# A change to a kernel

A Trainium2 kernel in raw Bass for eight cores. Each change is traced through the code before it is run; then its result is given, and at the end why.

## The inputs

From the reference program:

~~~python
D_MODEL = 1024
BATCH = 32
SEQ = 256
DEPTH = 2
DEC_BATCH = 8
DEC_SEQ = 4096
PAST_LEN = 256
GRID_W = 64
N_EVEN = (DEPTH + 1) // 2
N_ODD = DEPTH // 2
EPS = 1e-6
MLA_HEADS = 4
Q_LORA = 256
KV_LORA = 128
QK_NOPE = 128
QK_ROPE = 64
V_DIM = 128
MLA_WIDTH = MLA_HEADS * V_DIM
ROPE_THETA = 10000.0
Q_BLOCK = 128
POOL_WINDOWS = (2, 4, 8, 16)
POOL_GROUP = 128
POOL_WIDTH = len(POOL_WINDOWS) * POOL_GROUP
MIX_WIDTH_AB = MLA_WIDTH + POOL_WIDTH
SPLITS_AB = (Q_LORA, Q_LORA + KV_LORA, Q_LORA + KV_LORA + QK_ROPE,
             Q_LORA + KV_LORA + QK_ROPE + MLA_WIDTH,
             Q_LORA + KV_LORA + QK_ROPE + MLA_WIDTH + POOL_WIDTH)
IN_AB = Q_LORA + KV_LORA + QK_ROPE + MLA_WIDTH + 2 * POOL_WIDTH
CHUNK = 128
SGU_GROUPS = 4
C_WIDTH = D_MODEL
SGU_GROUP_DIM = C_WIDTH // SGU_GROUPS
IN_C = 3 * C_WIDTH
def setup_inputs(seed: int = 0) -> dict:
    key = jax.random.key(seed)
    ks = jax.random.split(key, 32)
    f32 = jnp.float32
    def nrm(k, shape, s=1.0):
        return jax.random.normal(k, shape, f32) * s
    def gain(k, shape):
        return 1.0 + 0.02 * jax.random.normal(k, shape, f32)
    D = D_MODEL
    return {
        "x_prompt": nrm(ks[0], (BATCH, SEQ, D)),
        "x_sample": nrm(ks[1], (DEC_BATCH, DEC_SEQ, D)),
        "cache_ckv": nrm(ks[2], (DEC_BATCH, N_EVEN, PAST_LEN, KV_LORA)),
        "cache_kpe": nrm(ks[3], (DEC_BATCH, N_EVEN, PAST_LEN, QK_ROPE)),
        "c": nrm(ks[4], (DEC_BATCH, D)),
        "c_ctx": nrm(ks[5], (D,)),
        "w_ada": nrm(ks[6], (DEPTH, D, 3 * D), 0.5 * D ** -0.5),
        "b_ada": nrm(ks[7], (DEPTH, 3 * D), 0.01),
        "norm_pre": gain(ks[8], (DEPTH, D)),
        "norm_post": gain(ks[9], (DEPTH, D)),
        "w_in_ap": nrm(ks[10], (N_EVEN, D, IN_AB), D ** -0.5),
        "q_norm": gain(ks[11], (N_EVEN, Q_LORA)),
        "w_uq": nrm(ks[12], (N_EVEN, Q_LORA, MLA_HEADS * (QK_NOPE + QK_ROPE)), Q_LORA ** -0.5),
        "kv_norm": gain(ks[13], (N_EVEN, KV_LORA)),
        "w_ukv": nrm(ks[14], (N_EVEN, KV_LORA, MLA_HEADS * (QK_NOPE + V_DIM)), KV_LORA ** -0.5),
        "w_pool": nrm(ks[15], (N_EVEN, len(POOL_WINDOWS), POOL_GROUP, POOL_GROUP), POOL_GROUP ** -0.5),
        "pool_scale": gain(ks[16], (N_EVEN, POOL_WIDTH)),
        "w_out_ap": nrm(ks[17], (N_EVEN, MIX_WIDTH_AB, D), MIX_WIDTH_AB ** -0.5),
        "w_in_c": nrm(ks[18], (N_ODD, D, IN_C), D ** -0.5),
        "sgu_ln_g": gain(ks[19], (N_ODD, C_WIDTH)),
        "sgu_ln_b": nrm(ks[20], (N_ODD, C_WIDTH), 0.01),
        "w_s": nrm(ks[21], (N_ODD, SGU_GROUPS, CHUNK, CHUNK), CHUNK ** -0.5),
        "b_s": gain(ks[22], (N_ODD, SGU_GROUPS, CHUNK)),
        "w_out_c": nrm(ks[23], (N_ODD, C_WIDTH, D), C_WIDTH ** -0.5),
    }
~~~

## The kernel

This version passes the check below. Parts that the changes do not touch are left out, as marked.

~~~python
import math
from contextlib import ExitStack
import numpy as np
import concourse.bass as bass
import concourse.mybir as mybir
from concourse.bass_utils import run_bass_kernel_spmd
F32 = mybir.dt.float32
BF16 = mybir.dt.bfloat16
AF = mybir.ActivationFunctionType
ALU = mybir.AluOpType
D = 1024
NCORES = 8
S_T = 4096
P_SEQ = 4
P_T = 256
PAST = 256
EPS = 1e-6
SM_SCALE = 192.0 ** -0.5
POOL_W = (2, 4, 8, 16)
QL0, KV0, KPE0, GA0, PI0, GB0 = 0, 256, 384, 448, 960, 1472
N_SB = S_T // 512
N_BLOCKS = N_SB + P_SEQ * P_T // 512
N_CACHED = (S_T + PAST) // 128
N_KEYS = N_CACHED + P_SEQ * P_T // 128
ARENA, ARENA_END = 16512, 229344
def block(b):
    sample = b < N_SB
    return dict(b=b, sample=sample, j=0 if sample else 1, key0=4 * b if sample else N_CACHED + 4 * (b - N_SB))
def make_plan():
# ... lines 30 to 33 left out
    def stage(k, adds=None, slot=False, **kw):
        if slot:
            sl = rot[0] % 4
            rot[0] += 1
            kw.update(sl=sl, sn=n["s%d" % sl])
            adds = dict(adds or {}, **{"s%d" % sl: 1})
        plan.append(dict(n, k=k, **kw))
        for name, by in (adds or {}).items():
            n[name] += by
        return plan[-1]
    def spots(k, last):
        return [(s["sl"], s["sn"] + 1) for s in plan if s["k"] == k][-last:]
    def norm1(b):
        stage("norm1", {"rs": 1, "sq": 4, "xn": 4}, **block(b))
    def trans1(b):
        for p in range(2):
            stage("trans1", {"t": 1}, slot=True, p=p, **block(b))
    def pooled(b, u_sl, sb_sl):
        for p in range(2):
            stage("pool", {"p": 1}, slot=True, p=p, u_sl=u_sl[2 * b:2 * b + 3], g_sl=sb_sl[2 * b:2 * b + 2], **block(b))
    stage("setup")
    rot[0] = 2
    stage("ada0", {"ada": 16}, slot=True)
    norm1(0)
    stage("ada0row", slot=True)
    stage("ada0fin", slot=True)
    trans1(0)
    u_sl, sb_sl = [], []
    for b in range(N_BLOCKS):
        B = block(b)
        stage("prefetch1", **B)
        t_sl = spots("trans1", 2)
        for p in range(2):
            stage("k", {"rs": 1, "sq": 4, "kd": 1}, slot=True, p=p, t_sl=t_sl, **B)
        if b == 0:
            stage("foldq", slot=True)
            for p in range(4):
                stage("foldu", slot=True, p=p)
        for p in range(2):
            stage("u", {"u": 1}, slot=True, p=p, fold_sl=spots("foldu", 4), **B)
        u_sl = spots("u", 2 * N_BLOCKS)
        if b + 1 < N_BLOCKS:
            norm1(b + 1)
        for p in range(2):
            stage("gate", {"g": 1}, slot=True, p=p, p_sl=(), **B)
        stage("qt", {"qt": 1}, slot=True, **B)
        if b == 0:
            stage("cache", slot=True)
# ... lines 82 to 97 left out
    def scores(f):
        if f < len(flat):
            i, u, jk = flat[f]
            sl = f % 2
            stage("s", {"s%d" % sl: 1}, i=i, jk=jk, sl=sl, sn=n["s%d" % sl], first=jk == 0 and u["hp"] == 0 and u["seq"] == 0,
                  **{k: u[k] for k in ("b", "sample", "hp", "seq", "key0")})
    def tail(f):
        for k, i, u, h, fin in later.pop(f, []):
            stage(k, {"m": 1}, i=i, h=h, **u)
            if fin:
                stage("store2", {"tail": 1}, **u)
                if u["b"] + 2 < N_BLOCKS:
                    stage("load2", **block(u["b"] + 2))
# ... lines 111 to 117 left out
        sl = f % 2
# ... lines 119 to 140 left out
    def out1(b, t):
        stage("a", {"rs": 1, "sq": 1, "a": 1}, slot=True, t=t, **block(b))
        return plan[-1]
    def out2(s):
        stage("a2", {"rs": 1, "sq": 1, "a2": 1}, psl=s["sl"], psn=s["sn"], prs=s["rs"], t=s["t"], **block(s["b"]))
        return plan[-1]
    def out3(s):
        stage("a3", {"a3": 1}, prs=s["rs"], t=s["t"], **block(s["b"]))
    def fin1(b, t):
        stage("d", {"rs": 1, "sq": 1, "d": 1}, slot=True, t=t, **block(b))
        return plan[-1]
    def fin2(s):
        stage("d2", {"d2": 1}, psl=s["sl"], psn=s["sn"], prs=s["rs"], t=s["t"], **block(s["b"]))
    def trans3(b):
        for p in range(2):
            stage("trans3", {"h": 1}, slot=True, p=p, **block(b))
    def vals(b, t):
        stage("v", {"rs": 1, "v": 1}, slot=True, t=t, t_sl=spots("trans3", 2), **block(b))
        return plan[-1]
    def vnorm(s):
        stage("vn", {"vn": 1}, prs=s["rs"], t=s["t"], pv=s["v"], **block(s["b"]))
    def ug(b, c):
        stage("ug", {"ug": 1}, slot=True, c=c, **block(b))
    def sv(b, c):
        stage("sv", {"sv": 1}, slot=True, c=c, **block(b))
# ... lines 166 to 231 left out
def build_program():
    nc = bass.Bass("TRN2", target_bir_lowering=False)
    def din(name, shape):
        return nc.dram_tensor(name, list(shape), F32, kind="ExternalInput").ap()
    def dout(name, shape):
        return nc.dram_tensor(name, list(shape), F32, kind="ExternalOutput").ap()
    xs = din("xs", [S_T, D])
    xp = din("xp", [P_SEQ * P_T, D])
    cckv = din("cckv", [PAST, 128])
    ckpe = din("ckpe", [PAST, 64])
    condT = din("condT", [128, 8, 2])
    w_ada0 = din("w_ada0", [D, 2 * D])
    w_ada1 = din("w_ada1", [32, 128, D])
    b_ada0 = din("b_ada0", [128, 2, 8])
    b_ada1 = din("b_ada1", [128, 4, 8])
    npre_c = din("npre_c", [128, 2, 8])
    npost_c = din("npost_c", [128, 2, 8])
    w_k = din("w_k", [D, 448])
    w_g = din("w_g", [D, D])
    w_piT = din("w_piT", [128, 4, D])
    w_pool = din("w_pool", [128, 4, 128])
    pscale = din("pscale", [1, 512])
    qnorm_c = din("qnorm_c", [128, 2])
    w_uqT = din("w_uqT", [128, 4, 256])
    w_ukT = din("w_ukT", [128, 4, 128])
    w_qpe = din("w_qpe", [128, 2, 4, 128])
    kvn = din("kvn", [1, 128])
# ... lines 259 to 261 left out
    ln_gc = din("ln_gc", [128, 8])
    ln_bc = din("ln_bc", [128, 8])
# ... lines 264 to 267 left out
    id2_d = din("id2", [128, 2])
# ... lines 269 to 275 left out
    q_d = nc.dram_tensor("q_d", [N_BLOCKS, 128, 6, 512], BF16, kind="Internal").ap()
    sa_d = nc.dram_tensor("sa_d", [N_BLOCKS, 128, 4, 512], F32, kind="Internal").ap()
    mix_d = nc.dram_tensor("mix_d", [N_BLOCKS, 128, 8, 512], BF16, kind="Internal").ap()
    gp_d = nc.dram_tensor("gp_d", [2, 2, D], F32, kind="Internal").ap()
    sc_d = nc.dram_tensor("sc_d", [2, D], F32, kind="Internal").ap()
    with ExitStack() as es:
        where = [ARENA]
        def at(name, shape, dt):
            size = int(np.prod(shape[1:])) * (4 if dt == F32 else 2)
            t = nc.alloc_sbuf_tensor_at("sb_" + name, list(shape), dt, offset=where[0])
            where[0] += -(-size // 32) * 32
            return t
# ... lines 288 to 290 left out
        kvn_bc = at("kvn_bc", [128, 128], F32)
        scT = at("scT", [128, 8, 2], F32)
        condc = at("condc", [128, 8, 2], F32)
        badac0 = at("badac0", [128, 2, 8], F32)
        badac1 = at("badac1", [128, 4, 8], F32)
        nprec = at("nprec", [128, 2, 8], F32)
        npostc = at("npostc", [128, 2, 8], F32)
        qnc = at("qnc", [128, 2], F32)
        lngc = at("lngc", [128, 8], F32)
        lnbc = at("lnbc", [128, 8], F32)
        mod0 = at("mod0", [128, 2, 8, 2], F32)
        mod1 = at("mod1", [128, 4, 8, 2], F32)
        Gc = [at("Gc%d" % l, [128, 8, 2], F32) for l in range(2)]
        Sc = [mod0[:, 0], mod1[:, 1]]
        gPc = at("gPc", [128, 2, 2, 8], F32)
        id2 = at("id2", [128, 2], F32)
        mhalf = at("mhalf", [128, 4], F32)
        ms = at("ms", [128, 8, 4], F32)
        epsd = at("epsd", [128, 8, 4], F32)
        rstd = at("rstd", [128, 8, 4], F32)
# ... lines 311 to 317 left out
        phase1 = where[0]
        x1 = at("x1", [128, 8, D], F32)
# ... lines 320 to 322 left out
        W_g = at("W_g", [128, 8, 1024], BF16)
        W_u = at("W_u", [128, 8, 512], BF16)
# ... lines 325 to 337 left out
        sa = at("sa", [128, 2, 4, 512], F32)
        sb = at("sb", [128, 4, 512], F32)
        where[0] = stage0
        ada_f = at("ada_f", [128, 8, D], F32)
        where[0] = stage0 + 36864
        temps = where[0]
        where[0] = phase1 + 40960
        ada_r = at("ada_r", [128, 2 * D], F32)
        where[0] = temps
        qb = at("qb", [128, 2, 6, 512], BF16)
        mixb = at("mixb", [128, 2, 4, 512], BF16)
# ... lines 349 to 351 left out
        end1 = where[0]
        where[0] = temps
        W_piT = at("W_piT", [128, 4, D], BF16)
        W_pool = at("W_pool", [128, 4, 128], BF16)
        W_uqT = at("W_uqT", [128, 4, 256], BF16)
        W_ukT = at("W_ukT", [128, 4, 128], BF16)
        psc_bc = at("psc_bc", [128, 512], F32)
        W_pef = at("W_pef", [128, 2, 4, 128], F32)
        where[0] = phase1
        q2 = at("q2", [128, 2, 6, 512], BF16)
        sa2 = at("sa2", [128, 2, 4, 512], F32)
        where[0] = phase1 + 32768
        PT = at("PT", [128, 2, D], BF16)
        where[0] = phase1 + 40960
# ... lines 366 to 377 left out
        where[0] = ARENA_END - 81920 - 4096
# ... lines 379 to 385 left out
        where[0] = early3
# ... lines 387 to 390 left out
        where[0] = base
# ... lines 392 to 409 left out
        SL = [es.enter_context(nc.psum_tensor("ps_%d" % i, [128, 1024], F32)) for i in range(4)]
# ... lines 411 to 414 left out
        def sem(name):
            return es.enter_context(nc.semaphore("s_" + name))
        full = [sem("full%d" % i) for i in range(4)]
        free = [sem("free%d" % i) for i in range(4)]
        full_o, free_o, full_m, free_m = sem("full_o"), sem("free_o"), sem("full_m"), sem("free_m")
        cond_in, small_in, pef_in, ident_in, foldq_in, foldu_in = sem("cond_in"), sem("small_in"), sem("pef_in"), sem("ident_in"), sem("foldq_in"), sem("foldu_in")
        wk_in, wga_in, wg_in, cache_in, wuv_in, ws_in = sem("wk_in"), sem("wga_in"), sem("wg_in"), sem("cache_in"), sem("wuv_in"), sem("ws_in")
        bands_in, w_out_in, w_inc_in, w_outc_in = sem("bands_in"), sem("w_out_in"), sem("w_inc_in"), sem("w_outc_in")
        ada_in = [sem("ada_in%d" % i) for i in range(8)]
        ada_done, sct_ok, mod0_ok = sem("ada_done"), sem("sct_ok"), sem("mod0_ok")
        x_in = [sem("x_in%d" % i) for i in range(2)]
        ropeT_in, ropeK_in = sem("ropeT_in"), sem("ropeK_in")
        sq_ok, rstd_ok, eps_ok, dve_step = sem("sq_ok"), sem("rstd_ok"), sem("eps_ok"), sem("dve_step")
# ... lines 428 to 433 left out
        scb_in, sc_out, adad_ok, gp_ok, gp_out = sem("scb_in"), sem("sc_out"), sem("adad_ok"), sem("gp_ok"), sem("gp_out")
# ... lines 435 to 442 left out
        w_g_v = w_g.rearrange("(k p) n -> p k n", p=128)
# ... lines 444 to 446 left out
        def rows(b, t0, nt, src, dst=False):
            r0 = b * 512 + t0 * 128 if b < N_SB else (b - N_SB) * 512 + t0 * 128
            ap = (xs if b < N_SB else xp) if src == "x" else (ys if b < N_SB else yp)
            return ap[r0:r0 + nt * 128, :].rearrange("(t p) c -> p t c", p=128)
        def key_tile(a, t):
            return (a["key0"] + t) * 128
        def O_acc(n_, width=129):
            return O_bank[n_ // 3][:, (n_ % 3) * 130:(n_ % 3) * 130 + width]
        def sync_program():
            e = nc.sync
            for a in plan:
                k = a["k"]
                if k == "setup":
                    e.dma_start(out=condc[:], in_=condT[:]).then_inc(cond_in, 16)
                elif k == "ada0":
                    for i in range(16):
                        if i == 8:
                            for dst, src in ((badac0, b_ada0), (badac1, b_ada1), (nprec, npre_c), (npostc, npost_c),
                                         (qnc, qnorm_c), (lngc, ln_gc), (lnbc, ln_bc), (id2, id2_d)):
                                e.dma_start(out=dst[:], in_=src[:]).then_inc(small_in, 16)
                            e.dma_start(out=kvn_bc[:], in_=kvn.partition_broadcast(128)).then_inc(small_in, 16)
                            for t in range(4):
                                e.dma_start(out=x1[:, t, :], in_=rows(0, t, 1, "x")[:, 0, :]).then_inc(x_in[0], 16)
                        if i >= 8:
                            e.wait_ge(ada_done, i - 7)
                        e.dma_start(out=ada_f[:, i % 8, :],
                                    in_=w_ada0[(i // 2) * 128:(i // 2 + 1) * 128, (i % 2) * D:(i % 2 + 1) * D]).then_inc(ada_in[i % 8], 16)
                    e.dma_start(out=W_pef[:], in_=w_qpe[:]).then_inc(pef_in, 16)
                    e.dma_start(out=psc_bc[:], in_=pscale.partition_broadcast(128)).then_inc(pef_in, 16)
                    e.dma_start(out=ropeK[:], in_=rope_k[0:512].rearrange("(t p) c -> p t c", p=128)).then_inc(ropeK_in, 16)
                    e.dma_start(out=ropeT[:], in_=rope_t[:, :, 0:512]).then_inc(ropeT_in, 16)
                    e.wait_ge(foldu_in, 32)
                    e.wait_ge(wga_in, 128)
                    for t in range(4):
                        e.dma_start(out=x1[:, 4 + t, :], in_=rows(1, t, 1, "x")[:, 0, :]).then_inc(x_in[1], 16)
                elif k == "prefetch1":
                    b = a["b"]
                    if b == 3:
                        for j in range(2):
                            e.dma_start(out=sc_d[j].rearrange("(c p) -> p c", p=128), in_=scT[:, :, j], allow_slow_non_contiguous=True).then_inc(sc_out, 16)
                    if b + 2 < N_BLOCKS:
                        e.wait_ge(xn_ok, 4 * (b + 1))
                        for t in range(4):
# ... lines 490 to 519 left out
                elif k == "end1":
                    for sl, v in a["p_sl"]:
                        e.wait_ge(free[sl], v)
                    b = N_BLOCKS - 1
                    e.dma_start(out=mix_d[b, :, 4:8, :], in_=mixb[:, b % 2]).then_inc(mixb_out[b % 2], 16)
                    e.wait_ge(sc_out, 32)
                    e.dma_start(out=bs_bc[:], in_=b_s.partition_broadcast(128)).then_inc(scb_in, 16)
                    for j in range(2):
                        e.dma_start(out=sc_bc[:, j, :], in_=sc_d[j:j + 1, :].partition_broadcast(128)).then_inc(scb_in, 16)
# ... lines 529 to 589 left out
        def tensor_program():
            e = nc.tensor
            def over_k(out, lhs, rhs, last):
                for kk in range(8):
                    ins = e.matmul(out, lhs(kk), rhs(kk), start=kk == 0, stop=kk == 7)
                if last is not None:
                    ins.then_inc(last)
            for a in plan:
                k = a["k"]
                if "sl" in a and k != "pv":
                    S, Sb, done = SL[a["sl"]], SLb[a["sl"]], full[a["sl"]]
                    if a["sn"]:
                        e.wait_ge(free[a["sl"]], a["sn"])
                if k == "ada0":
                    e.wait_ge(sct_ok, 1)
                    for i in range(16):
                        e.wait_ge(ada_in[i % 8], 16 * (i // 8 + 1))
                        for c in range(2):
                            ins = e.matmul(SL[2 + i % 2][0:2, c * 512:(c + 1) * 512], scT[:, i // 2, :],
                                           ada_f[:, i % 8, c * 512:(c + 1) * 512], start=i < 2, stop=i >= 14)
                        ins.then_inc(ada_done if i < 14 else full[2 + i % 2])
                elif k == "ada0fin":
                    for i in range(2):
                        e.wait_ge(free[2 + i], 1)
                    for i in range(16):
                        ins = e.matmul(S[:, 2 * i:2 * i + 2], ada_r[0:2, i * 128:(i + 1) * 128], id2[0:2, :], start=True, stop=True)
                    ins.then_inc(done)
                elif k == "foldq":
# ... lines 618 to 740 left out
                elif k == "pv":
# ... lines 742 to 744 left out
                    P_ = PT[:, a["sl"]]
# ... lines 746 to 826 left out
        def scalar_program():
            e = nc.scalar
            def square(out, src, scale, sq, col):
                if sq >= 2:
                    e.wait_ge(sq_ok, sq - 1)
                e.activation(out=out, in_=src, func=AF.Square, scale=scale, accum_out=col).then_inc(sq_ok)
            for a in plan:
                k = a["k"]
                r = a["rs"] % 8
                if k == "setup":
                    e.wait_ge(cond_in, 16)
                    e.activation(out=scT[:], in_=condc[:], func=AF.Silu).then_inc(sct_ok)
                elif k == "norm1":
                    p = a["b"] % 2
                    e.wait_ge(x_in[p], 64 * (a["b"] // 2 + 1))
                    for t in range(4):
                        square(junk1[:, (a["sq"] + t) % 2], x1[:, 4 * p + t, :], 1.0 / 32.0, a["sq"] + t, ms[:, r, t:t + 1])
                elif k == "ada0row":
                    e.wait_ge(full[2], 1)
                    e.activation(out=ada_r[0:2, 0:D], in_=SL[2][0:2, :], func=AF.Identity).then_inc(free[2])
                elif k == "trans1" and a["p"] == 0:
                    if a["b"] == 0:
                        e.wait_ge(mod0_ok, 1)
                    e.wait_ge(full[a["sl"]], a["sn"] + 1)
# ... lines 851 to 858 left out
                            s_ = a["sq"] + 2 * i + n_
                            square(junk1[:, s_ % 2, 0:w], SL[a["sl"]][:, i * 512 + c0:i * 512 + c0 + w], w ** -0.5, s_,
                                   ms[:, r, 2 * i + n_:2 * i + n_ + 1])
                elif k == "u":
                    e.wait_ge(full[a["sl"]], a["sn"] + 1)
                    u0 = (4 * a["b"] + 2 * a["p"]) % 12
                    e.activation(out=u_ring[:, u0:u0 + 2, :].rearrange("p t c -> p (t c)"), in_=SL[a["sl"]][:], func=AF.Identity).then_inc(free[a["sl"]])
# ... lines 866 to 914 left out
        def vector_program():
            e = nc.vector
            steps = [0]
            def step(ins):
                ins.then_inc(dve_step)
                steps[0] += 1
            def after_step():
                e.wait_ge(dve_step, steps[0])
            for a in plan:
                k = a["k"]
                if "sl" in a:
                    S, Sb, sl, sn = SL[a["sl"]], SLb[a["sl"]], a["sl"], a["sn"]
                if k == "setup":
                    e.memset(ckv_aug[:, :, 128:130], 1.0)
                    e.memset(ones[:], 1.0)
                elif k == "ada0row":
                    e.wait_ge(full[3], 1)
                    e.tensor_copy(out=ada_r[0:2, D:2 * D], in_=SL[3][0:2, :]).then_inc(free[3])
                elif k == "ada0fin":
                    e.wait_ge(small_in, 144)
                    e.wait_ge(full[sl], sn + 1)
                    src = S[:, 0:32].rearrange("p (a c j) -> p a c j", a=2, c=8)
                    for j in range(2):
                        ins = e.tensor_tensor(out=mod0[:, :, :, j], in0=src[:, :, :, j], in1=badac0[:], op=ALU.add)
                    ins.then_inc(free[sl])
                    e.wait_ge(free[sl], sn + 1)
                    for j in range(2):
                        ins = e.scalar_tensor_tensor(out=Gc[0][:, :, j], in0=mod0[:, 1, :, j], scalar=1.0, in1=nprec[:, 0, :],
                                                     op0=ALU.add, op1=ALU.mult)
                    ins.then_inc(mod0_ok)
                    e.wait_ge(mod0_ok, 1)
                elif k == "foldq":
                    e.wait_ge(pef_in, 32)
                    e.wait_ge(full[sl], sn + 1)
                    for m in range(2):
                        ins = e.tensor_scalar(out=W_q[:, m, 0:4, :].rearrange("p h c -> p (h c)"), in0=S[:, m * 512:(m + 1) * 512],
# ... lines 951 to 954 left out
                                              scalar1=qnc[:, m:m + 1], scalar2=None, op0=ALU.mult)
                        ins.then_inc(w_ok)
                    e.wait_ge(free[sl], sn + 1)
                elif k == "foldu":
                    e.wait_ge(pef_in, 32)
                    e.wait_ge(full[sl], sn + 1)
                    for i in range(2):
                        ins = e.tensor_tensor(out=W_u[:, 2 * a["p"] + i, :], in0=S[:, i * 512:(i + 1) * 512], in1=psc_bc[:], op=ALU.mult)
                    ins.then_inc(free[sl])
                elif k == "norm1":
                    p, r = a["b"] % 2, a["rs"]
                    e.wait_ge(rstd_ok, r + 1)
                    for t in range(4):
                        e.tensor_scalar(out=xn[:, t, :], in0=x1[:, 4 * p + t, :], scalar1=rstd[:, r % 8, t:t + 1], scalar2=None,
                                        op0=ALU.mult).then_inc(xn_ok)
                elif k == "trans1" and a["p"] == 1:
                    e.wait_ge(full[sl], sn + 1)
                    for c in range(4):
                        ins = e.tensor_scalar(out=hT[:, 4 + c, :], in0=Sb[:, c * 512:(c + 1) * 512], scalar1=Gc[0][:, 4 + c, a["j"]:a["j"] + 1],
                                              scalar2=Sc[0][:, 4 + c, a["j"]:a["j"] + 1], op0=ALU.mult, op1=ALU.add)
                    ins.then_inc(free[sl])
                elif k == "k":
# ... lines 977 to 990 left out
                    if sample:
                        if p == 0:
                            e.wait_ge(ropeK_in, 16 * (a["b"] + 1))
                        C, R = ropeK[:, 2 * p:2 * p + 2, 0:64], ropeK[:, 2 * p:2 * p + 2, 64:128]
# ... lines 995 to 1021 left out
                elif k == "pool":
# ... lines 1023 to 1025 left out
                        e.wait_ge(mixb_out[b % 2], 16 * (b // 2))
                    for sl2, v in a["g_sl"]:
                        e.wait_ge(free[sl2], v)
                    e.tensor_tensor(out=mixb[:, b % 2, 2 * p:2 * p + 2].rearrange("p t c -> p (t c)"), in0=S[:],
                                    in1=sb[:, 2 * p:2 * p + 2].rearrange("p t c -> p (t c)"), op=ALU.mult).then_inc(free[sl])
                elif k == "q" and a["p"] >= 2:
                    b, hp = a["b"], a["p"] - 2
                    dst = qb[:, b % 2, 4 + hp, :]
# ... lines 1034 to 1190 left out
        def gpsimd_program():
            e = nc.gpsimd
            def root(src, r, w):
                e.tensor_scalar(out=epsd[:, r % 8, 0:w], in0=src, scalar1=EPS, scalar2=None, op0=ALU.add).then_inc(eps_ok)
                e.wait_ge(eps_ok, r + 2)
                e.tensor_tensor(out=rstd[:, r % 8, 0:w], in0=epsd[:, r % 8, 0:w], in1=mhalf[:, 0:w], op=ALU.pow).then_inc(rstd_ok)
            for a in plan:
# ... lines 1198 to 1203 left out
                    for kk in range(8):
                        e.dma_start(out=W_k[:, kk, :], in_=w_k_v[:, kk, :]).then_inc(wk_in, 16)
                elif k == "ada0":
                    e.wait_ge(ada_done, 12)
                    e.dma_start(out=W_pool[:], in_=w_pool[:]).then_inc(foldu_in, 16)
                    e.dma_start(out=W_piT[:], in_=w_piT[:]).then_inc(foldu_in, 16)
                elif k == "norm1":
                    e.wait_ge(sq_ok, a["sq"] + 4)
                    root(ms[:, a["rs"] % 8, 0:4], a["rs"], 4)
                    if a["b"] == 0:
                        for kk in range(8):
                            e.dma_start(out=W_g[:, kk, 0:512], in_=w_g_v[:, kk, 0:512]).then_inc(wga_in, 16)
                        for kk in range(8):
                            e.dma_start(out=W_g[:, kk, 512:1024], in_=w_g_v[:, kk, 512:1024]).then_inc(wg_in, 16)
                        e.dma_start(out=ckv_aug[:, N_CACHED - 2:N_CACHED, 0:128], in_=cckv.rearrange("(t p) c -> p t c", p=128)).then_inc(cache_in, 16)
# ... lines 1219 to 1249 left out
def _host_constants():
    ident = np.eye(128, dtype=np.float32)
    T = 512
    bands = np.zeros((128, 4, 416), np.float32)
    t = np.arange(T)
    for g, w in enumerate(POOL_W):
        lo = np.clip(t - w // 2, 0, T)
        hi = np.clip(t + w - w // 2, 0, T)
        A = np.zeros((T, T), np.float64)
# ... lines 1259 to 1271 left out
    C = np.concatenate([np.cos(ar), np.cos(ar), np.cos(ac), np.cos(ac)], axis=1)
    S = np.concatenate([-np.sin(ar), np.sin(ar), -np.sin(ac), np.sin(ac)], axis=1)
# ... lines 1274 to 1276 left out
_NC_CACHE = {}
def make_in_maps(x_prompt, x_sample, cache_ckv, cache_kpe, c, c_ctx, w_ada, b_ada, norm_pre, norm_post,
# ... lines 1279 to 1289 left out
    wa = f(w_ada)
    ba = f(b_ada).reshape(2, 3, 8, 128)
    rest = ((0, 2), (1, 0), (1, 1), (1, 2))
    shared = dict(
        w_ada0=f(wa[0][:, 0:2 * D]),
        w_ada1=f(np.concatenate([wa[l][:, p * D:(p + 1) * D].T.reshape(8, 128, D) for l, p in rest])),
        b_ada0=f(ba[0, 0:2].transpose(2, 0, 1)),
        b_ada1=f(np.stack([ba[l, p] for l, p in rest]).transpose(2, 0, 1)),
        npre_c=f(f(norm_pre).reshape(2, 8, 128).transpose(2, 0, 1)),
        npost_c=f(f(norm_post).reshape(2, 8, 128).transpose(2, 0, 1)),
        w_k=f(w_in[:, QL0:GA0]),
        w_g=f(np.concatenate([w_in[:, GA0:PI0], w_in[:, GB0:GB0 + 512]], axis=1)),
        w_piT=f(w_in[:, PI0:GB0].reshape(D, 4, 128).transpose(2, 1, 0)),
        w_pool=f(f(w_pool)[0].transpose(1, 0, 2)),
        pscale=f(pool_scale)[0].reshape(1, 512),
        qnorm_c=f(f(q_norm)[0].reshape(2, 128).T),
        w_uqT=f(w_uq4[:, :, 0:128].transpose(2, 1, 0)),
        w_ukT=f(w_ukv4[:, :, 0:128].transpose(2, 1, 0)),
        w_qpe=f(w_qpe.reshape(2, 128, 4, 128).transpose(1, 0, 2, 3)),
        kvn=f(kv_norm)[0].reshape(1, 128),
# ... lines 1310 to 1312 left out
        ln_gc=f(f(sgu_ln_g)[0].reshape(8, 128).T),
        ln_bc=f(f(sgu_ln_b)[0].reshape(8, 128).T),
# ... lines 1315 to 1320 left out
    for core in range(ncores):
        cond = np.stack([c[core], c_ctx], axis=0)
        m = dict(shared)
        m["xs"] = x_sample[core]
        m["xp"] = f(x_prompt[core * p_seq:(core + 1) * p_seq].reshape(p_seq * P_T, D))
        m["cckv"] = cache_ckv[core, 0]
        m["ckpe"] = cache_kpe[core, 0]
        m["condT"] = f(cond.reshape(2, 8, 128).transpose(2, 1, 0))
        in_maps.append(m)
    return in_maps
def assemble(outs, ncores=NCORES, p_seq=P_SEQ):
    y_sample = np.stack([outs[i]["ys"] for i in range(ncores)], axis=0).astype(np.float32)
    y_prompt = np.concatenate([outs[i]["yp"].reshape(p_seq, P_T, D) for i in range(ncores)], axis=0).astype(np.float32)
    new_ckv = np.concatenate([outs[i]["nckv"].reshape(p_seq, 1, P_T, 128) for i in range(ncores)], axis=0).astype(np.float32)
    new_kpe = np.concatenate([outs[i]["nkpe"].reshape(p_seq, 1, P_T, 64) for i in range(ncores)], axis=0).astype(np.float32)
    return (y_prompt, y_sample, new_ckv, new_kpe)
def kernel(**inputs):
    in_maps = make_in_maps(**inputs)
    if "nc" not in _NC_CACHE:
        _NC_CACHE["nc"] = build_program()
    res = run_bass_kernel_spmd(_NC_CACHE["nc"], in_maps, core_ids=list(range(NCORES)))
    return assemble(res.results)
~~~

## The check

Each version is built for the chip and then run in the instruction-level simulator with its race detector on. The run must end, and the outputs must be finite and agree with the reference within bounds. A version can fail by a data race, a semaphore race, a deadlock, NaN or inf, wrong values, a read of memory that it has not written, or a refusal by the build. The simulator fills memory that was never written with NaN and refuses most reads of bytes that still belong to an earlier tile.

## Change 1, to the kernel above

~~~diff
--- before.py
+++ after.py
@@ -23,6 +23,7 @@
 N_CACHED = (S_T + PAST) // 128
 N_KEYS = N_CACHED + P_SEQ * P_T // 128
 ARENA, ARENA_END = 16512, 229344
+S_SLOTS = (1, 2)
 def block(b):
     sample = b < N_SB
     return dict(b=b, sample=sample, j=0 if sample else 1, key0=4 * b if sample else N_CACHED + 4 * (b - N_SB))
@@ -48,16 +49,20 @@
     def trans1(b):
         for p in range(2):
             stage("trans1", {"t": 1}, slot=True, p=p, **block(b))
+    def gates1(B):
+        for p in range(2):
+            stage("gate", {"g": 1}, slot=True, p=p, p_sl=(), **B)
     def pooled(b, u_sl, sb_sl):
         for p in range(2):
             stage("pool", {"p": 1}, slot=True, p=p, u_sl=u_sl[2 * b:2 * b + 3], g_sl=sb_sl[2 * b:2 * b + 2], **block(b))
     stage("setup")
     rot[0] = 2
-    stage("ada0", {"ada": 16}, slot=True)
+    stage("ada0", slot=True)
     norm1(0)
-    stage("ada0row", slot=True)
+    trans1(0)
     stage("ada0fin", slot=True)
-    trans1(0)
+    for sl, v in spots("trans1", 2):
+        stage("evac1", sl=sl, sn=v - 1, p=int((sl, v) == spots("trans1", 1)[0]), **block(0))
     u_sl, sb_sl = [], []
     for b in range(N_BLOCKS):
         B = block(b)
@@ -66,6 +71,7 @@
         for p in range(2):
             stage("k", {"rs": 1, "sq": 4, "kd": 1}, slot=True, p=p, t_sl=t_sl, **B)
         if b == 0:
+            gates1(B)
             stage("foldq", slot=True)
             for p in range(4):
                 stage("foldu", slot=True, p=p)
@@ -74,8 +80,8 @@
         u_sl = spots("u", 2 * N_BLOCKS)
         if b + 1 < N_BLOCKS:
             norm1(b + 1)
-        for p in range(2):
-            stage("gate", {"g": 1}, slot=True, p=p, p_sl=(), **B)
+        if b:
+            gates1(B)
         stage("qt", {"qt": 1}, slot=True, **B)
         if b == 0:
             stage("cache", slot=True)
@@ -240,7 +246,9 @@
     cckv = din("cckv", [PAST, 128])
     ckpe = din("ckpe", [PAST, 64])
     condT = din("condT", [128, 8, 2])
-    w_ada0 = din("w_ada0", [D, 2 * D])
+    w_ada0s = din("w_ada0s", [D, D])
+    w_ada0b = din("w_ada0b", [8, 128, D])
+    cond = din("cond", [2, D])
     w_ada1 = din("w_ada1", [32, 128, D])
     b_ada0 = din("b_ada0", [128, 2, 8])
     b_ada1 = din("b_ada1", [128, 4, 8])
@@ -250,7 +258,7 @@
     w_g = din("w_g", [D, D])
     w_piT = din("w_piT", [128, 4, D])
     w_pool = din("w_pool", [128, 4, 128])
-    pscale = din("pscale", [1, 512])
+    pscale_c = din("pscale_c", [128, 4])
     qnorm_c = din("qnorm_c", [128, 2])
     w_uqT = din("w_uqT", [128, 4, 256])
     w_ukT = din("w_ukT", [128, 4, 128])
@@ -304,6 +312,7 @@
         Sc = [mod0[:, 0], mod1[:, 1]]
         gPc = at("gPc", [128, 2, 2, 8], F32)
         id2 = at("id2", [128, 2], F32)
+        psc = at("psc", [128, 4], F32)
         mhalf = at("mhalf", [128, 4], F32)
         ms = at("ms", [128, 8, 4], F32)
         epsd = at("epsd", [128, 8, 4], F32)
@@ -338,11 +347,11 @@
         sa = at("sa", [128, 2, 4, 512], F32)
         sb = at("sb", [128, 4, 512], F32)
         where[0] = stage0
-        ada_f = at("ada_f", [128, 8, D], F32)
+        ada_f0 = at("ada_f0", [128, 8, D], F32)
         where[0] = stage0 + 36864
         temps = where[0]
         where[0] = phase1 + 40960
-        ada_r = at("ada_r", [128, 2 * D], F32)
+        ada_r = at("ada_r", [128, D], F32)
         where[0] = temps
         qb = at("qb", [128, 2, 6, 512], BF16)
         mixb = at("mixb", [128, 2, 4, 512], BF16)
@@ -355,8 +364,16 @@
         W_pool = at("W_pool", [128, 4, 128], BF16)
         W_uqT = at("W_uqT", [128, 4, 256], BF16)
         W_ukT = at("W_ukT", [128, 4, 128], BF16)
-        psc_bc = at("psc_bc", [128, 512], F32)
         W_pef = at("W_pef", [128, 2, 4, 128], F32)
+        where[0] = end1 - 8192
+        sc0 = at("sc0", [128, 2, D], F32)
+        where[0] = phase1 + 16384
+        ada_f1 = at("ada_f1", [128, 4, D], F32)
+        where[0] = phase1 + 32768 + 8192 + 8192 + 7168
+        ada_f2 = at("ada_f2", [128, 4, D], F32)
+        ada_j0 = at("ada_j0", [128, 2, D], BF16)
+        ada_p = [ada_f2[:, 0], ada_f2[:, 1], ada_f1[:, 0], ada_f1[:, 1]] + [ada_f0[:, 2 * i] for i in range(4)]
+        ada_d = [ada_f2[:, 2], ada_f2[:, 3], ada_f1[:, 2], ada_f1[:, 3]] + [ada_f0[:, 2 * i + 1] for i in range(4)]
         where[0] = phase1
         q2 = at("q2", [128, 2, 6, 512], BF16)
         sa2 = at("sa2", [128, 2, 4, 512], F32)
@@ -420,8 +437,9 @@
         cond_in, small_in, pef_in, ident_in, foldq_in, foldu_in = sem("cond_in"), sem("small_in"), sem("pef_in"), sem("ident_in"), sem("foldq_in"), sem("foldu_in")
         wk_in, wga_in, wg_in, cache_in, wuv_in, ws_in = sem("wk_in"), sem("wga_in"), sem("wg_in"), sem("cache_in"), sem("wuv_in"), sem("ws_in")
         bands_in, w_out_in, w_inc_in, w_outc_in = sem("bands_in"), sem("w_out_in"), sem("w_inc_in"), sem("w_outc_in")
-        ada_in = [sem("ada_in%d" % i) for i in range(8)]
-        ada_done, sct_ok, mod0_ok = sem("ada_done"), sem("sct_ok"), sem("mod0_ok")
+        adap_in, adad_in = [sem("adap_in%d" % i) for i in range(8)], [sem("adad_in%d" % i) for i in range(8)]
+        adap_done, mods_ok, row_ok, ident2_in = sem("adap_done"), sem("mods_ok"), sem("row_ok"), sem("ident2_in")
+        sct_ok, mod0_ok = sem("sct_ok"), sem("mod0_ok")
         x_in = [sem("x_in%d" % i) for i in range(2)]
         ropeT_in, ropeK_in = sem("ropeT_in"), sem("ropeK_in")
         sq_ok, rstd_ok, eps_ok, dve_step = sem("sq_ok"), sem("rstd_ok"), sem("eps_ok"), sem("dve_step")
@@ -458,32 +476,21 @@
                 k = a["k"]
                 if k == "setup":
                     e.dma_start(out=condc[:], in_=condT[:]).then_inc(cond_in, 16)
+                    e.dma_start(out=sc0[:].rearrange("p j c -> p (j c)"), in_=cond.rearrange("j c -> (j c)").unsqueeze(0).partition_broadcast(128)).then_inc(cond_in, 16)
                 elif k == "ada0":
-                    for i in range(16):
-                        if i == 8:
-                            for dst, src in ((badac0, b_ada0), (badac1, b_ada1), (nprec, npre_c), (npostc, npost_c),
-                                         (qnc, qnorm_c), (lngc, ln_gc), (lnbc, ln_bc), (id2, id2_d)):
-                                e.dma_start(out=dst[:], in_=src[:]).then_inc(small_in, 16)
-                            e.dma_start(out=kvn_bc[:], in_=kvn.partition_broadcast(128)).then_inc(small_in, 16)
-                            for t in range(4):
-                                e.dma_start(out=x1[:, t, :], in_=rows(0, t, 1, "x")[:, 0, :]).then_inc(x_in[0], 16)
-                        if i >= 8:
-                            e.wait_ge(ada_done, i - 7)
-                        e.dma_start(out=ada_f[:, i % 8, :],
-                                    in_=w_ada0[(i // 2) * 128:(i // 2 + 1) * 128, (i % 2) * D:(i % 2 + 1) * D]).then_inc(ada_in[i % 8], 16)
+                    for i in range(8):
+                        e.dma_start(out=ada_p[i], in_=w_ada0s[i * 128:(i + 1) * 128, :]).then_inc(adap_in[i], 16)
+                        e.dma_start(out=ada_d[i], in_=w_ada0b[i]).then_inc(adad_in[i], 16)
+                    e.wait_ge(sct_ok, 3)
+                    e.dma_start(out=sc_d.rearrange("j c -> (j c)").unsqueeze(0), in_=sc0[0:1].rearrange("p j c -> p (j c)")).then_inc(sc_out, 16)
                     e.dma_start(out=W_pef[:], in_=w_qpe[:]).then_inc(pef_in, 16)
-                    e.dma_start(out=psc_bc[:], in_=pscale.partition_broadcast(128)).then_inc(pef_in, 16)
                     e.dma_start(out=ropeK[:], in_=rope_k[0:512].rearrange("(t p) c -> p t c", p=128)).then_inc(ropeK_in, 16)
                     e.dma_start(out=ropeT[:], in_=rope_t[:, :, 0:512]).then_inc(ropeT_in, 16)
                     e.wait_ge(foldu_in, 32)
-                    e.wait_ge(wga_in, 128)
                     for t in range(4):
                         e.dma_start(out=x1[:, 4 + t, :], in_=rows(1, t, 1, "x")[:, 0, :]).then_inc(x_in[1], 16)
                 elif k == "prefetch1":
                     b = a["b"]
-                    if b == 3:
-                        for j in range(2):
-                            e.dma_start(out=sc_d[j].rearrange("(c p) -> p c", p=128), in_=scT[:, :, j], allow_slow_non_contiguous=True).then_inc(sc_out, 16)
                     if b + 2 < N_BLOCKS:
                         e.wait_ge(xn_ok, 4 * (b + 1))
                         for t in range(4):
@@ -522,7 +529,7 @@
                         e.wait_ge(free[sl], v)
                     b = N_BLOCKS - 1
                     e.dma_start(out=mix_d[b, :, 4:8, :], in_=mixb[:, b % 2]).then_inc(mixb_out[b % 2], 16)
-                    e.wait_ge(sc_out, 32)
+                    e.wait_ge(sc_out, 16)
                     e.dma_start(out=bs_bc[:], in_=b_s.partition_broadcast(128)).then_inc(scb_in, 16)
                     for j in range(2):
                         e.dma_start(out=sc_bc[:, j, :], in_=sc_d[j:j + 1, :].partition_broadcast(128)).then_inc(scb_in, 16)
@@ -596,22 +603,21 @@
                     ins.then_inc(last)
             for a in plan:
                 k = a["k"]
-                if "sl" in a and k != "pv":
+                if "sl" in a and k not in ("pv", "evac1"):
                     S, Sb, done = SL[a["sl"]], SLb[a["sl"]], full[a["sl"]]
                     if a["sn"]:
                         e.wait_ge(free[a["sl"]], a["sn"])
                 if k == "ada0":
                     e.wait_ge(sct_ok, 1)
-                    for i in range(16):
-                        e.wait_ge(ada_in[i % 8], 16 * (i // 8 + 1))
+                    for i in range(8):
+                        e.wait_ge(adap_in[i], 16)
                         for c in range(2):
-                            ins = e.matmul(SL[2 + i % 2][0:2, c * 512:(c + 1) * 512], scT[:, i // 2, :],
-                                           ada_f[:, i % 8, c * 512:(c + 1) * 512], start=i < 2, stop=i >= 14)
-                        ins.then_inc(ada_done if i < 14 else full[2 + i % 2])
+                            ins = e.matmul(S[0:2, c * 512:(c + 1) * 512], scT[:, i, :], ada_p[i][:, c * 512:(c + 1) * 512], start=i == 0, stop=i == 7)
+                        ins.then_inc(adap_done if i < 7 else done)
                 elif k == "ada0fin":
-                    for i in range(2):
-                        e.wait_ge(free[2 + i], 1)
-                    for i in range(16):
+                    e.wait_ge(ident2_in, 16)
+                    e.wait_ge(row_ok, 1)
+                    for i in range(8):
                         ins = e.matmul(S[:, 2 * i:2 * i + 2], ada_r[0:2, i * 128:(i + 1) * 128], id2[0:2, :], start=True, stop=True)
                     ins.then_inc(done)
                 elif k == "foldq":
@@ -834,17 +840,26 @@
                 k = a["k"]
                 r = a["rs"] % 8
                 if k == "setup":
-                    e.wait_ge(cond_in, 16)
+                    for dst, src in ((badac0, b_ada0), (badac1, b_ada1), (nprec, npre_c), (npostc, npost_c), (qnc, qnorm_c), (lngc, ln_gc),
+                                     (lnbc, ln_bc), (psc, pscale_c)):
+                        e.dma_start(out=dst[:], in_=src[:]).then_inc(small_in, 16)
+                    e.dma_start(out=kvn_bc[:], in_=kvn.partition_broadcast(128)).then_inc(small_in, 16)
+                    e.dma_start(out=id2[:], in_=id2_d[:]).then_inc(ident2_in, 16)
+                    for t in range(4):
+                        e.dma_start(out=x1[:, t, :], in_=rows(0, t, 1, "x")[:, 0, :]).then_inc(x_in[0], 16)
+                    e.wait_ge(cond_in, 32)
                     e.activation(out=scT[:], in_=condc[:], func=AF.Silu).then_inc(sct_ok)
+                    for j in range(2):
+                        e.activation(out=sc0[:, j], in_=sc0[:, j], func=AF.Silu).then_inc(sct_ok)
                 elif k == "norm1":
                     p = a["b"] % 2
                     e.wait_ge(x_in[p], 64 * (a["b"] // 2 + 1))
                     for t in range(4):
                         square(junk1[:, (a["sq"] + t) % 2], x1[:, 4 * p + t, :], 1.0 / 32.0, a["sq"] + t, ms[:, r, t:t + 1])
-                elif k == "ada0row":
+                elif k == "ada0fin":
                     e.wait_ge(full[2], 1)
-                    e.activation(out=ada_r[0:2, 0:D], in_=SL[2][0:2, :], func=AF.Identity).then_inc(free[2])
-                elif k == "trans1" and a["p"] == 0:
+                    e.activation(out=ada_r[0:2, :], in_=SL[2][0:2, :], func=AF.Identity).then_inc(row_ok)
+                elif k == ("trans1" if a.get("b") else "evac1") and a["p"] == 0:
                     if a["b"] == 0:
                         e.wait_ge(mod0_ok, 1)
                     e.wait_ge(full[a["sl"]], a["sn"] + 1)
@@ -859,6 +874,10 @@
                             s_ = a["sq"] + 2 * i + n_
                             square(junk1[:, s_ % 2, 0:w], SL[a["sl"]][:, i * 512 + c0:i * 512 + c0 + w], w ** -0.5, s_,
                                    ms[:, r, 2 * i + n_:2 * i + n_ + 1])
+                elif k == "foldu":
+                    e.wait_ge(full[a["sl"]], a["sn"] + 1)
+                    e.activation(out=W_u[:, 2 * a["p"]:2 * a["p"] + 2, :].rearrange("p k c -> p (k c)"), in_=SL[a["sl"]][:],
+                                 func=AF.Identity).then_inc(free[a["sl"]])
                 elif k == "u":
                     e.wait_ge(full[a["sl"]], a["sn"] + 1)
                     u0 = (4 * a["b"] + 2 * a["p"]) % 12
@@ -920,6 +939,14 @@
                 steps[0] += 1
             def after_step():
                 e.wait_ge(dve_step, steps[0])
+            def modulation(i):
+                e.wait_ge(sct_ok, 3)
+                e.wait_ge(adad_in[i], 16)
+                for j in range(2):
+                    if i:
+                        e.wait_ge(mods_ok, 2 * i - 1 + j)
+                    e.scalar_tensor_tensor(out=ada_j0[:, j], in0=ada_d[i], scalar=1.0, in1=sc0[:, j], op0=ALU.mult, op1=ALU.mult,
+                                           accum_out=mod0[:, 0, i, j:j + 1]).then_inc(mods_ok)
             for a in plan:
                 k = a["k"]
                 if "sl" in a:
@@ -927,15 +954,18 @@
                 if k == "setup":
                     e.memset(ckv_aug[:, :, 128:130], 1.0)
                     e.memset(ones[:], 1.0)
-                elif k == "ada0row":
-                    e.wait_ge(full[3], 1)
-                    e.tensor_copy(out=ada_r[0:2, D:2 * D], in_=SL[3][0:2, :]).then_inc(free[3])
+                elif k == "ada0":
+                    for i in range(6):
+                        modulation(i)
                 elif k == "ada0fin":
+                    for i in range(6, 8):
+                        modulation(i)
                     e.wait_ge(small_in, 144)
+                    e.wait_ge(mods_ok, 16)
                     e.wait_ge(full[sl], sn + 1)
-                    src = S[:, 0:32].rearrange("p (a c j) -> p a c j", a=2, c=8)
                     for j in range(2):
-                        ins = e.tensor_tensor(out=mod0[:, :, :, j], in0=src[:, :, :, j], in1=badac0[:], op=ALU.add)
+                        e.tensor_tensor(out=mod0[:, 1, :, j], in0=S[:, 0:16].rearrange("p (c j) -> p c j", j=2)[:, :, j], in1=badac0[:, 1], op=ALU.add)
+                        ins = e.tensor_tensor(out=mod0[:, 0, :, j], in0=mod0[:, 0, :, j], in1=badac0[:, 0], op=ALU.add)
                     ins.then_inc(free[sl])
                     e.wait_ge(free[sl], sn + 1)
                     for j in range(2):
@@ -944,7 +974,7 @@
                     ins.then_inc(mod0_ok)
                     e.wait_ge(mod0_ok, 1)
                 elif k == "foldq":
-                    e.wait_ge(pef_in, 32)
+                    e.wait_ge(pef_in, 16)
                     e.wait_ge(full[sl], sn + 1)
                     for m in range(2):
                         ins = e.tensor_scalar(out=W_q[:, m, 0:4, :].rearrange("p h c -> p (h c)"), in0=S[:, m * 512:(m + 1) * 512],
@@ -955,19 +985,13 @@
                                               scalar1=qnc[:, m:m + 1], scalar2=None, op0=ALU.mult)
                         ins.then_inc(w_ok)
                     e.wait_ge(free[sl], sn + 1)
-                elif k == "foldu":
-                    e.wait_ge(pef_in, 32)
-                    e.wait_ge(full[sl], sn + 1)
-                    for i in range(2):
-                        ins = e.tensor_tensor(out=W_u[:, 2 * a["p"] + i, :], in0=S[:, i * 512:(i + 1) * 512], in1=psc_bc[:], op=ALU.mult)
-                    ins.then_inc(free[sl])
                 elif k == "norm1":
                     p, r = a["b"] % 2, a["rs"]
                     e.wait_ge(rstd_ok, r + 1)
                     for t in range(4):
                         e.tensor_scalar(out=xn[:, t, :], in0=x1[:, 4 * p + t, :], scalar1=rstd[:, r % 8, t:t + 1], scalar2=None,
                                         op0=ALU.mult).then_inc(xn_ok)
-                elif k == "trans1" and a["p"] == 1:
+                elif k == ("trans1" if a.get("b") else "evac1") and a["p"] == 1:
                     e.wait_ge(full[sl], sn + 1)
                     for c in range(4):
                         ins = e.tensor_scalar(out=hT[:, 4 + c, :], in0=Sb[:, c * 512:(c + 1) * 512], scalar1=Gc[0][:, 4 + c, a["j"]:a["j"] + 1],
@@ -1026,8 +1050,11 @@
                         e.wait_ge(mixb_out[b % 2], 16 * (b // 2))
                     for sl2, v in a["g_sl"]:
                         e.wait_ge(free[sl2], v)
-                    e.tensor_tensor(out=mixb[:, b % 2, 2 * p:2 * p + 2].rearrange("p t c -> p (t c)"), in0=S[:],
-                                    in1=sb[:, 2 * p:2 * p + 2].rearrange("p t c -> p (t c)"), op=ALU.mult).then_inc(free[sl])
+                    for i in range(2):
+                        g = 2 * p + i
+                        ins = e.scalar_tensor_tensor(out=mixb[:, b % 2, g], in0=S[:, i * 512:(i + 1) * 512], scalar=psc[:, g:g + 1], in1=sb[:, g],
+                                                     op0=ALU.mult, op1=ALU.mult)
+                    ins.then_inc(free[sl])
                 elif k == "q" and a["p"] >= 2:
                     b, hp = a["b"], a["p"] - 2
                     dst = qb[:, b % 2, 4 + hp, :]
@@ -1204,15 +1231,16 @@
                     for kk in range(8):
                         e.dma_start(out=W_k[:, kk, :], in_=w_k_v[:, kk, :]).then_inc(wk_in, 16)
                 elif k == "ada0":
-                    e.wait_ge(ada_done, 12)
+                    e.wait_ge(adap_done, 6)
+                    e.wait_ge(mods_ok, 8)
+                    for kk in range(8):
+                        e.dma_start(out=W_g[:, kk, 0:512], in_=w_g_v[:, kk, 0:512]).then_inc(wga_in, 16)
                     e.dma_start(out=W_pool[:], in_=w_pool[:]).then_inc(foldu_in, 16)
                     e.dma_start(out=W_piT[:], in_=w_piT[:]).then_inc(foldu_in, 16)
                 elif k == "norm1":
                     e.wait_ge(sq_ok, a["sq"] + 4)
                     root(ms[:, a["rs"] % 8, 0:4], a["rs"], 4)
                     if a["b"] == 0:
-                        for kk in range(8):
-                            e.dma_start(out=W_g[:, kk, 0:512], in_=w_g_v[:, kk, 0:512]).then_inc(wga_in, 16)
                         for kk in range(8):
                             e.dma_start(out=W_g[:, kk, 512:1024], in_=w_g_v[:, kk, 512:1024]).then_inc(wg_in, 16)
                         e.dma_start(out=ckv_aug[:, N_CACHED - 2:N_CACHED, 0:128], in_=cckv.rearrange("(t p) c -> p t c", p=128)).then_inc(cache_in, 16)
@@ -1291,7 +1319,8 @@
     ba = f(b_ada).reshape(2, 3, 8, 128)
     rest = ((0, 2), (1, 0), (1, 1), (1, 2))
     shared = dict(
-        w_ada0=f(wa[0][:, 0:2 * D]),
+        w_ada0s=f(wa[0][:, D:2 * D]),
+        w_ada0b=f(wa[0][:, 0:D].T.reshape(8, 128, D)),
         w_ada1=f(np.concatenate([wa[l][:, p * D:(p + 1) * D].T.reshape(8, 128, D) for l, p in rest])),
         b_ada0=f(ba[0, 0:2].transpose(2, 0, 1)),
         b_ada1=f(np.stack([ba[l, p] for l, p in rest]).transpose(2, 0, 1)),
@@ -1301,7 +1330,7 @@
         w_g=f(np.concatenate([w_in[:, GA0:PI0], w_in[:, GB0:GB0 + 512]], axis=1)),
         w_piT=f(w_in[:, PI0:GB0].reshape(D, 4, 128).transpose(2, 1, 0)),
         w_pool=f(f(w_pool)[0].transpose(1, 0, 2)),
-        pscale=f(pool_scale)[0].reshape(1, 512),
+        pscale_c=f(f(pool_scale)[0].reshape(4, 128).T),
         qnorm_c=f(f(q_norm)[0].reshape(2, 128).T),
         w_uqT=f(w_uq4[:, :, 0:128].transpose(2, 1, 0)),
         w_ukT=f(w_ukv4[:, :, 0:128].transpose(2, 1, 0)),
@@ -1325,6 +1354,7 @@
         m["xp"] = f(x_prompt[core * p_seq:(core + 1) * p_seq].reshape(p_seq * P_T, D))
         m["cckv"] = cache_ckv[core, 0]
         m["ckpe"] = cache_kpe[core, 0]
+        m["cond"] = f(cond)
         m["condT"] = f(cond.reshape(2, 8, 128).transpose(2, 1, 0))
         in_maps.append(m)
     return in_maps
~~~

### Trace

1. The diff in order.
- Constants: `S_SLOTS`, read by no printed line.
- Plan: `gates1`; `ada0row` removed; `trans1(0)` moved ahead of `ada0fin`; two `evac1` stages; block 0's gates ahead of `foldq`.
- DRAM inputs: `w_ada0s`, `w_ada0b`, `cond`, `pscale_c`.
- SBUF: `psc`, `ada_f0/1/2`, `sc0`, `ada_j0`, smaller `ada_r`, no `psc_bc`.
- Semaphores: `adap_in`, `adad_in`, `adap_done`, `mods_ok`, `row_ok`, `ident2_in`.
- Sync: new ada loads, one `sc_out` store, and small loads moved away.
- Tensor: eight K steps into one slot, `ada0fin` gated by `row_ok`, `evac1` excluded from slot waits.
- Scalar: small DMAs, Silu on `sc0`, `ada0fin` row copy, `evac1`, `foldu`.
- Vector: `modulation`, new `ada0fin`, no `foldu`, pool multiply with `psc`.
- GpSimd: earlier `W_g` low half behind two new waits.
- Host: matching arrays.

2. Slots from `rot[0] = 2`. `ada0` takes slot 2 with sn 0. `trans1(0)` takes 3 and 0 with sn 0. `ada0fin` takes 1 with sn 0. The `evac1` stages pass explicit `sl` and no `slot=True`, so they consume no slot; `sn=v - 1` gives 0 for both, with p 0 on slot 3 and p 1 on slot 0. For block 0, `k` takes 2 and 3, gates 0 and 1, `foldq` 2, `foldu` 3, 0, 1, 2, and `u` 3 and 0. `stage` bumps `s2` after `ada0` even with `adds=None`, because of `dict(adds or {}, ...)`. Hence `k`, p 0, carries sl 2 and sn 1.

3. Do the new DMA counts meet their waits? `small_in` gets eight small loads plus `kvn_bc`, which is 9 × 16 = 144, as Vector waits. `id2` has its own semaphore, 16. `pef_in` is now one load, 16. `cond_in` is two loads, 32. `sc_out` is one store, 16. These agree.

4. Does `modulation` use an illegal or unwritten operand? Trip 0 waits `sct_ok` 3 and `adad_in[0]` 16; both inputs are SBUF and start at partition 0. The j = 1 trip waits `mods_ok` only from i = 1, but it writes another `ada_j0` half. Trip i = 5 waits 9 and 10; i = 7 waits 13 and 14. `ada0fin` waits 16 before reading the accumulated columns. The trips close.

5. Can GpSimd's early load land on ada data? Its waits are `adap_done` 6 and `mods_ok` 8. `adap_done` 6 means K steps 0 to 5 are complete; `mods_ok` 8 means modulations 0 to 3 are complete. `ada_f2` holds p0, p1, d0, d1; `ada_f1` holds p2, p3, d2, d3. Both are therefore released. `x1[:, 4:8]`, at phase1 + 16384, is `ada_f1`'s range; Sync refills it after `foldu_in` 32, whose loads come behind the same waits. Vector makes 12 `mods_ok` increments in stage `ada0`, before its `norm1` wait, so these waits cause no cycle. The exact place of `stage0` and of `sc0` against the temporaries sits on lines left out.

6. Does the early transpose order still hold? Tensor runs `trans1(0)` in slots 3 and 0, then `ada0fin` after `row_ok`. Scalar reaches its `ada0fin` after `norm1`, waits `full[2]` 1 and copies SL[2] into `ada_r`. Tensor multiplies into SL[1]; Vector waits `full[1]` 1, adds the biases and raises `mod0_ok`. Vector's wait on that value precedes its `evac1`. Scalar's `evac1` also waits `mod0_ok`. The condition `k == ("trans1" if a.get("b") else "evac1")` keeps block 0's `trans1` out and later ones in. This closes for slots 3, 0 and 1.

7. Who releases slot 2 after `ada0`? The old stage read SL[2] with `.then_inc(free[2])`. Its replacement is `e.activation(out=ada_r[0:2, :], in_=SL[2][0:2, :], func=AF.Identity).then_inc(row_ok)`. That raises only `row_ok`. Vector's `ada0fin` raises `free[sl]`, but its `sl` is 1. The `ada0` branch on Vector runs only `modulation`, which raises `mods_ok`. Tensor's `ada0` last matmul raises `full[2]`, not `free[2]`.

8. Is `free[2]` needed? Tensor begins each slotted stage with `if a["sn"]: e.wait_ge(free[a["sl"]], a["sn"])`, and the exception tuple names only `pv` and `evac1`. For block 0's `k`, p 0, this is `free[2]` ≥ 1. The other early stages raise `free[3]`, `free[0]` and `free[1]`. The next stage with slot 2 is this `k` itself, and its consumer on Scalar squares `SL[a["sl"]]` only after a full count of sn + 1 = 2, which Tensor cannot produce while it waits. `foldq`, the next on slot 2 after it, is later on Tensor.

9. Could an unchanged line left out supply the increment? In the old program `free[2]` ≥ 1 was awaited by `trans1`, p 1, on slot 2 with sn 1, and the printed `ada0row` supplied exactly that unit. A further unit would have let the slot counts run one ahead. GpSimd cannot touch PSUM by the Trainium skill's PSUM page, so a release from there would not follow a read of its own. Nothing printed supplies the unit, and the printed `ada0` stage has no other reader of SL[2].

10. Remaining places. `foldu` moves to Scalar, waits the slot's full count and raises the slot's free count once, as the deleted Vector branch did; the weight scaling moves to the pool multiply, where `psc[:, g]` is a per-partition pointer and `in0` is the single PSUM tensor input. `psc` landed before `small_in` 144, which Vector awaited. The `w_ada0s` columns D to 2D feed `mod0[:, 1]`, and the transposed `w_ada0b` feeds `mod0[:, 0]`, consistent with `badac0`. These close.

11. Weighing. No unordered access was established in the prologue from printed lines. The missing slot 2 release does not depend on timing: Tensor stops at block 0's first `k`, and every other queue then runs dry waiting on it. The forecast is a hang.

Verdict before the run: it deadlocks (chance of passing: 4 in 100).

### Result

The version deadlocked.

~~~text
DeadlockException: Deadlock detected!
simulate(): machine quiescent with 5 timeline(s) still parked — deadlock:
  Core 0: ACT waits for PE, PE waits for ACT.
  Core 0: ACT is stuck at I-16437 (EventSemaphore, just before kernel.py:838): s_full2 (Sem102) is 1 and must be >= 2. PE I-1566 (Matmult, kernel.py:601) would add 1, but comes 19 instructions after I-1547, where PE is stuck; 108 more instructions would add to it.
  Core 0: PE is stuck at I-1547 (EventSemaphore, just after kernel.py:621): s_free2 (Sem106) is 0 and must be >= 1. ACT I-16466 (Activation, kernel.py:879) would add 1, but comes 29 instructions after I-16437, where ACT is stuck; 108 more instructions would add to it.
  Core 0: SP is stuck at I-174 (EventSemaphore, just before kernel.py:500): s_kd_ok (Sem159) is 0 and must be >= 2. DVE I-19010 (TensorTensor, kernel.py:1024) would add 1, but comes 10 instructions after I-19000, where DVE is stuck; 19 more instructions would add to it.
  Core 0: DVE is stuck at I-19000 (EventSemaphore, just before kernel.py:1008): s_rstd_ok (Sem155) is 1 and must be >= 2. PL I-692 (TensorTensor, kernel.py:1223) would add 1, but comes 3 instructions after I-689, where PL is stuck; 188 more instructions would add to it.
  Core 0: PL is stuck at I-689 (EventSemaphore, just before kernel.py:1221): s_sq_ok (Sem154) is 4 and must be >= 8. ACT I-16439 (Activation, kernel.py:838) would add 1, but comes 2 instructions after I-16437, where ACT is stuck; 235 more instructions would add to it.
~~~

## Trying a fix

Steps 7 and 8 found this fault: PE I-1547 waits for s_free2 ≥ 1 at block 0's first `k`, while ACT I-16437 waits for s_full2 ≥ 2. The `ada0fin` row copy must release slot 2; that same count can order Tensor's `ada_r` read.

~~~diff
--- before.py
+++ after.py
@@ -617,5 +617,5 @@
                 elif k == "ada0fin":
                     e.wait_ge(ident2_in, 16)
-                    e.wait_ge(row_ok, 1)
+                    e.wait_ge(free[2], 1)
                     for i in range(8):
                         ins = e.matmul(S[:, 2 * i:2 * i + 2], ada_r[0:2, i * 128:(i + 1) * 128], id2[0:2, :], start=True, stop=True)
@@ -859,5 +859,5 @@
                 elif k == "ada0fin":
                     e.wait_ge(full[2], 1)
-                    e.activation(out=ada_r[0:2, :], in_=SL[2][0:2, :], func=AF.Identity).then_inc(row_ok)
+                    e.activation(out=ada_r[0:2, :], in_=SL[2][0:2, :], func=AF.Identity).then_inc(free[2])
                 elif k == ("trans1" if a.get("b") else "evac1") and a["p"] == 0:
                     if a["b"] == 0:
~~~

The copy raises `free[2]` to 1 after reading SL[2] and writing `ada_r`, so both Tensor waits are met. The next unit on slot 2 comes only after block 0's `k`, so the count does not run ahead. No space changes. The remaining risk is a second fault beyond the stop, such as a later writer over `sc0` before the `sc_d` store has read it, or a left-out line that depends on the old gate order. Passing is likely. Chance of passing: 85 in 100.

The patched version passed the check.

The run confirms that the missing unit on `free[2]` was the whole of what the check found, and that the forecast's two doubts, `sc0` and the gate order, hide no fault it reports; the patched version was not run on a chip. The patch cures the fault. It gives up no overlap and no part of the change: the same copy still orders Tensor's `ada0fin`. `row_ok` stays declared, with no use in the printed lines.

## Why change 1 failed

Rule, from the code: Tensor opens each slotted stage with `if a["sn"]: e.wait_ge(free[a["sl"]], a["sn"])`, and `sn` counts earlier stages on that slot, so each stage that a later stage on its slot counts needs one unit on that slot's `free`, raised by whoever empties the slot. Before the change, `ada0row` raised it for `ada0`'s slot 2 after reading it, and Tensor's `ada0fin` waited for the same unit.

A chip would hang too (not run): both semaphore waits are unsatisfiable on any timing, the first cause the Trainium skill's page on debugging hangs lists.

The trace in hindsight. The forecast of a hang was right, and steps 7 and 8 decided it. Step 5 left the placement of `stage0` and `sc0` to lines left out; the patched version, which changes only the semaphore of one copy and of one wait, passes and so settles that doubt for the check. Step 9 could rule out only the printed lines as a source of the unit; the count of 0 in the message shows that no unseen line had supplied it either. Step 10 named no second fault, and the patched version's run showed none.

To carry over. When a PSUM slot's evacuation is rewritten to signal a new semaphore, check that the slot's old free count is still raised once for the next stage that waits on it.
